# A change to a kernel

A Trainium2 kernel in raw Bass. Each change is traced through the code before it is run; then its result is given, and at the end why.

## The inputs

From the reference program:

~~~python
D_MODEL = 1024
BATCH = 1
SEQ = 512
DEPTH = 2
N_ATTN_HEADS = 4
QK_NOPE_DIM = 128
QK_ROPE_DIM = 64
QK_HEAD_DIM = QK_NOPE_DIM + QK_ROPE_DIM
V_HEAD_DIM = 128
Q_RANK = 256
KV_RANK = 128
ATTN_WIDTH = N_ATTN_HEADS * V_HEAD_DIM
ROPE_THETA = 10000.0
Q_BLOCK = 128
CONV_CH = 512
CONV_WIDTH = 31
CONV_PAD = CONV_WIDTH // 2
D_MIX = ATTN_WIDTH + CONV_CH
IN_WIDTH = Q_RANK + KV_RANK + QK_ROPE_DIM + 2 * CONV_CH
N_EXPERTS = 16
CAPACITY_FACTOR = 2
EXPERT_FF = 1024
N_MOD = 6
EPS = 1e-6
DEPTH_2 = 1
N_MEM = 256
CHUNK = 128
A_GROUPS = 8
A_WIDTH = 1024
A_GROUP_DIM = A_WIDTH // A_GROUPS
B_HEADS = 10
B_WIDTH = 1280
B_HEAD_DIM = B_WIDTH // B_HEADS
CONV_WIDTH_2 = 4
LRU_C = 8.0
C_HEADS = 4
C_HEAD_DIM = 256
C_WIDTH = C_HEADS * C_HEAD_DIM
N_BRANCH = 3
IN_WIDTH_2 = 2 * A_WIDTH + 2 * B_WIDTH + C_WIDTH + N_BRANCH * D_MODEL
SPLIT_POINTS = (A_WIDTH, 2 * A_WIDTH, 2 * A_WIDTH + B_WIDTH, 2 * A_WIDTH + 2 * B_WIDTH,
                2 * A_WIDTH + 2 * B_WIDTH + C_WIDTH)
def setup_inputs(seed=0):
    out = dict(first_inputs(seed))
    for name, value in second_inputs(seed + 1).items():
        if name != "x":
            out[name + "_2"] = value
    return out
def setup_inputs(seed=0):
    import zlib
    import numpy as np
    out = dict(_drawn_inputs(seed))
    spreads = {}
    factors = {'q_latent_g': 8.0,
     'kv_latent_g': 3.834,
     'q_head_g': 7.658,
     'k_head_g': 7.41,
     'conv_b': 5.205,
     'conv_norm_b': 8.0}
    for name, (base, spread) in spreads.items():
        noise = np.random.default_rng([zlib.crc32(name.encode()), seed]).standard_normal(out[name].shape)
        drawn = base * np.exp(spread * noise) if base else spread * noise
        out[name] = __import__('jax').numpy.asarray(drawn.astype(out[name].dtype))
    for name, factor in factors.items():
        out[name] = (out[name] * factor).astype(out[name].dtype)
    return out
~~~

## The kernel

This version passes the check below. Parts that the changes do not touch are left out, as marked.

~~~python
import math
from contextlib import ExitStack
import concourse.bass as bass
from concourse import mybir
F32 = mybir.dt.float32
I32 = mybir.dt.int32
ALU = mybir.AluOpType
ACT = mybir.ActivationFunctionType
AX_X = mybir.AxisListType.X
P = 128
D = 1024
KT = D // P
S = 512
TT = S // P
DEPTH = 2
N_MOD = 6
HEADS, NOPE, ROPE, VD = 4, 128, 64, 128
QK = NOPE + ROPE
Q_RANK, KV_RANK = 256, 128
CONV_CH, TAPS = 512, 31
CT = CONV_CH // P
PAD = TAPS // 2
YW = S + 2 * PAD
EXPERTS, CAP = 16, 64
PAIRS = EXPERTS // 2
# ... lines 26 to 28 left out
HALF = 512
# ... lines 30 to 35 left out
TWO_PI_C = 2 * PI - TWO_PI_A - TWO_PI_B
ROUND = 1.5 * 2.0 ** 23
# ... lines 38 to 43 stand in the diff
    def __init__(self, engine, semaphore):
        self.engine, self.semaphore, self.count = engine, semaphore, 0
# ... lines 46 to 48 left out
    def settle(self):
        self.engine.wait_ge(self.semaphore, self.count)
def input_columns():
    first = Q_RANK + KV_RANK + ROPE
    return [c0 + c * P for c in range(CT) for c0 in (first + CONV_CH, first)] + [0, P, Q_RANK, Q_RANK + KV_RANK]
def input_weights(region, i):
    if i < 2 * CT:
        at = (i + 8) % 12 * KT * P
        return region[:, at:at + KT * P].rearrange("p (k n) -> p k n", k=KT)
    first = Q_RANK + KV_RANK + ROPE
# ... lines 59 to 64 stand in the diff
    return region[:, 0:TT * D].rearrange("p (k n) -> p k n", k=KT)
def ada_landed(c, n):
# ... lines 67 to 70 left out
def load_rows(sp, A, M, n, ahead):
    rowsA, rowsB = vector_rows(M)
    def at(name):
        return A[name][bass.ds(n, 1)]
    row = 0
# ... lines 76 to 81 left out
    for r, name in ((QRG, "q_head_g"), (KRG, "k_head_g")):
        sp.dma_start(rowsA[r:r + 1, :].rearrange("p (a n) -> p a n", a=2),
                     at(name)[:, NOPE:QK].unsqueeze(1).to_broadcast([1, 2, ROPE])).then_inc(ahead["rows"], 16)
    sp.dma_start(rowsB[0:TAPS * CT, :], at("conv_w").rearrange("a t (c p) -> (a t c) p", p=P)).then_inc(ahead["rows"], 16)
def load_ada(sp, A, M, n, c, ahead):
    w_ada = A["w_ada"][bass.ds(n, 1)].rearrange("a (k p) n -> p (a k) n", p=P)
    sp.dma_start(ada_place(M, c), w_ada[:, :, HALF * c:HALF * (c + 1)]).then_inc(ahead["ada"][c], 16)
def load_input(sp, A, M, n, ahead):
# ... lines 90 to 97 stand in the diff
    c_rows, ones = M["one_hot_T"][:, 0:P], M["ones"]
    tables = M["ring"][:, TT * D + S:TT * D + 3 * S]
    cos, sin = tables[:, 0:S], tables[:, S:2 * S]
    pos_i = M["ring"][:, TT * D:TT * D + S].bitcast(I32)
# ... lines 102 to 104 left out
        sem(n) for n in ("x_turned", "c_turned", "x_kept", "c_act", "ones_set"))
    angle_ready, p_step, p_act = sem("angle_ready"), sem("p_step"), sem("p_act")
    with nc.Block() as block:
        @block.sync
        def _(sp):
            sp.dma_start(const[:], A["const"]).then_inc(const_in, 16)
            sp.dma_start(pos_i, A["positions"].to_broadcast([P, S])).then_inc(pos_in, 16)
            sp.dma_start(c_rows[0:KT, :], A["c"].rearrange("a (t p) -> (a t) p", p=P)).then_inc(c_in, 16)
            for t in range(TT):
                sp.dma_start(x_tok[:, t], A["x"][0, t * P:(t + 1) * P]).then_inc(x_in[t], 16)
# ... lines 115 to 121 stand in the diff
        def _(pe):
            pe.wait_ge(const_in, 16)
            pe.wait_ge(c_in, 16)
            pe.transpose(ps[:, 7, 0:KT], c_rows[0:KT, :], ident[0:KT, 0:KT]).then_inc(c_turned, 1)
# ... lines 126 to 172 left out
def layer(nc, A, sem, M, l, ahead):
    ps, const, xT, ring, scr = M["ps"], M["const"], M["xT"], M["ring"], M["scr"]
    ident, rot = const[:, C_IDENT:C_IDENT + P], const[:, C_ROT:C_ROT + P]
    eps = const[:, C_EPS6:C_EPS6 + 1]
    slot_row, slot_col = const[:, C_SLOT:C_SLOT + P], const[:, C_PSLOT:C_PSLOT + 1]
    ones = M["ones"]
    pair = const[:, C_PAIR:C_PAIR + 3 * GROUP // 2]
    cos, sin = ring[:, TABLES:TABLES + S], ring[:, TABLES + S:TABLES + 2 * S]
    hy, h_tok, one_hot_T = M["hy"], M["h_tok"], M["one_hot_T"]
# ... lines 182 to 185 left out
    vec, convw, mod, smod = (M[n] for n in ("vec", "convw", "mod", "smod"))
    CHUNK = TT * D
    ada = [ada_place(M, i) for i in ADA_PLACES]
# ... lines 189 to 194 left out
    first = Q_RANK + KV_RANK + ROPE
    in_cols = input_columns()
    IN_TILES = len(in_cols)
    w_in, w_in_low = ([input_weights(M[n], i) for i in range(IN_TILES)] for n in ("ring", "ring_r"))
# ... lines 199 to 206 left out
    chunk = [ring[:, i * CHUNK:(i + 1) * CHUNK].rearrange("p (k n) -> p k n", k=4) for i in range(6)]
# ... lines 208 to 217 left out
    sqs, acc, sig, krg = cut(one_hot_T, 0, 11), cut(one_hot_T, 11, 4), one_hot_T[:, 15 * HALF:16 * HALF], M["krg"]
# ... lines 219 to 224 left out
    root, head_rms, kd = M["krg"][:, 0:P], rin[:, 2, :], rin[:, 3, :]
# ... lines 226 to 236 left out
    rowsT_done, vec_ready, ada_in = sem("rowsT_done"), sem("vec_ready"), ahead["ada"]
# ... lines 238 to 241 left out
        sem(n) for n in ("w_in_split", "w_in_ready", "h_split", "h_low_ready", "prod_ready", "prod_used", "w_out_split", "w_out_ready", "mix_split", "mix_ready"))
# ... lines 243 to 246 left out
        sem(n) for n in ("qk_mm", "qk_ev", "rot_mm", "roped", "head_ss", "head_root", "head_cols", "kd_ready", "kb_mm", "qk_ready"))
    s_done, nm_ready, exp_done, prob_ready, t_done, pt_ev, pv_done, pv_ev = (
        sem(n) for n in ("s_done", "nm_ready", "exp_done", "prob_ready", "t_done", "pt_ev", "pv_done", "pv_ev"))
    conv_dve, cmean, cdev, csq, cvar, croot, cinv, cbc, cnorm, cmix = (
        sem(n) for n in ("conv_dve", "cmean", "cdev", "csq", "cvar", "croot", "cinv", "cbc", "cnorm", "cmix"))
    wout_done, x1_ready = sem("wout_done"), sem("x1_ready")
    r_mm, rT_kept, r_done, r_sub, r_exp, aff_ready, affT_done, htok_mm, htok_ev, rank_ready, rankT_done = (
        sem(n) for n in ("r_mm", "rT_kept", "r_done", "r_sub", "r_exp", "aff_ready", "affT_done", "htok_mm", "htok_ev", "rank_ready", "rankT_done"))
    chunk_in, early_in = [sem(f"chunk_in{i}") for i in range(6)], [sem(f"early_in{i}") for i in range(EARLY)]
    xe_kept, xeT_mm = sem("xe_kept"), sem("xeT_mm")
    chunk_used, s_built, xe_mm, xe_ready, st_mm, st_free, sg_ready, hid_ready, hidT_mm, hidT_ready, ye_free = (
        sem(n) for n in ("chunk_used", "s_built", "xe_mm", "xe_ready", "st_mm", "st_free", "sg_ready", "hid_ready", "hidT_mm", "hidT_ready", "ye_free"))
    ye_hi_ready, ye_lo_ready, out_done, x2_ready = (sem(n) for n in ("ye_hi_ready", "ye_lo_ready", "out_done", "x2_ready"))
# ... lines 260 to 267 left out
    def at(name):
        return A[name][bass.ds(l, 1)]
    with nc.Block() as block:
        @block.sync
        def _(sp):
            w_ada = at("w_ada").rearrange("a (k p) n -> p (a k) n", p=P)
            w = at("w_in").rearrange("a (k p) n -> p (a k) n", p=P)
            def ada_chunk(c):
# ... lines 276 to 281 stand in the diff
                    for i in (2 * piece, 2 * piece + 1):
                        sp.dma_start(w_in[i], w[:, :, in_cols[i]:in_cols[i] + P]).then_inc(w_in_in[piece], 16)
                else:
                    sp.wait_ge(ahead["tables"], 16)
                    sp.dma_start(ring[:, CHUNK:CHUNK + KT * first].rearrange("p (k n) -> p k n", k=KT), w[:, :, 0:first]).then_inc(w_in_in[piece], 16)
# ... lines 287 to 320 left out
            with sp.If(l < DEPTH - 1):
                after, used = (l + 1) % DEPTH, 6 * EXPERTS
                for c in range(3):
                    sp.wait_ge(chunk_used, used - (5 - c))
# ... lines 325 to 332 stand in the diff
            pool.memset(w_r[:, :, EXPERTS:GROUP], 0.0)
# ... lines 334 to 336 left out
            for c, taps in POOL_TAPS.items():
# ... lines 338 to 355 left out
        def _(pe):
            def grouped_sum(bank, col, x, start, stop):
                for g in range(TT):
                    mm = pe.matmul(ps[GROUP * g:GROUP * (g + 1), bank, col:col + P], ones[:, 0:GROUP], x[:, g * P:(g + 1) * P], start=start, stop=stop)
                return mm
            def broadcast(bank, x):
                for g in range(TT):
                    first = ident[:, GROUP * g:GROUP * g + 1].to_broadcast([P, P])
# ... lines 364 to 635 left out
            expert(EXPERTS - 2, False)
            pe.wait_ge(xe_ready, EXPERTS)
# ... lines 638 to 643 stand in the diff
                for kt in range(KT):
# ... lines 645 to 648 left out
                    act.activation(scr[:, kt % 4, :], xT[:, kt, :], ACT.Square).then_inc(n_sq, 1)
                act.wait_ge(n_ss, KT * (k + 1))
                act.activation(root, ps[:, 6 - 6 * k, 0:P], ACT.Sqrt, bias=eps, scale=1.0 / D).then_inc(n_root, 1)
            def modulate(k, shift):
                for kt in range(KT):
                    act.wait_ge(n_xn, KT * k + kt + 1)
                    act.activation(hT[:, kt, :], hT[:, kt, :], ACT.Identity, bias=mod[:, shift + kt:shift + kt + 1],
                                   scale=smod[:, KT * k + kt:KT * k + kt + 1]).then_inc(h_ready, 1)
# ... lines 657 to 662 stand in the diff
                if c >= 4:
                    act.wait_ge(ada_cols, c - 3)
                act.activation(ada_row[c % 4], ps[:, bank, 0:P], ACT.Copy).then_inc(ada_rows, 1)
            def w_in_split_tile(i):
                if i in (0, 2):
                    act.wait_ge(ahead["w_in"][i // 2], 32 * (l + 1))
# ... lines 669 to 677 left out
            def conv_products():
                n = 0
                for c, taps in POOL_TAPS.items():
                    for t in range(taps):
                        w, src = convw[:, t * CT + c:t * CT + c + 1], ypad[:, c, t:t + S]
# ... lines 683 to 821 left out
        def _(dve):
# ... lines 823 to 1005 left out
            def pair_of_experts(n, first, last):
                for r in range(2):
# ... lines 1008 to 1010 left out
                    rows = slice(CAP * r, CAP * (r + 1))
# ... lines 1012 to 1025 left out
def memory(nc, ctx):
    M = dict(ps=ctx.enter_context(nc.psum_tensor("ps", [P, 8, 512], F32)))
    with nc.sbuf_tensor("xT_r", [P, KT, S], FR) as rounded:
        M["xT_r"] = rounded
    for name, shape in dict(xT=[P, KT, S], const=[P, C_ALL], ones=[P, P]).items():
        M[name] = ctx.enter_context(nc.sbuf_tensor(name, shape, F32))
    return M
def memory1(nc, ctx, M):
    M = dict(M)
    shared = dict(hy=[P, 2 * KT * S], h_tok=[P, TT * D], one_hot_T=[P, EXPERTS * S], ring=[P, 6 * TT * D])
    with ExitStack() as rounded:
        halves = dict(ring=[P, 3 * TT * D], ring2=[P, 3 * TT * D])
        for name, shape in {**shared, **halves}.items():
            M[name + "_r"] = rounded.enter_context(nc.sbuf_tensor(name + "_r", shape, FR))
    for name, shape in dict(
        **shared, scr=[P, 4, S],
        krg=[P, S], c_col=[P, KT], vec=[P, NVEC], convw=[P, TAPS * CT],
        mod=[P, N_MOD * KT], smod=[P, 2 * KT], stat=[P, 112],
        lg=[P, TT, EXPERTS], aff=[P, TT, EXPERTS], rankT=[P, TT, EXPERTS], top8=[EXPERTS, 8],
        sel_e=[EXPERTS, P], gcol=[P, 1],
    ).items():
        M[name] = ctx.enter_context(nc.sbuf_tensor(name, shape, F32))
# ... lines 1048 to 1050 left out
GROUPS_A = 8
B_W, B_HEADS, TAPS_B = 1280, 10, 4
C_HEADS, C_DIM = 4, 256
A_W, C_W = 1024, C_HEADS * C_DIM
# ... lines 1055 to 1057 left out
LRU_C = 8.0
Z_U, Z_V, Z_X, Z_G, Z_Q, Z_M = 0, A_W, 2 * A_W, 2 * A_W + B_W, 2 * A_W + 2 * B_W, 2 * A_W + 2 * B_W + C_W
SLOTS, SLOT = 4, KT * 2 * P
O_BANKS = (2, 3, 4, 5, 6, 7, 1, 0)
V_SLOTS, U_SLOTS = (1, 2, 3, 4), (5, 6, 7, 8)
GROUP_CHUNKS = 3 * PER_GROUP
AHEAD = 2
# ... lines 1065 to 1071 stand in the diff
    flat, u, v, ob, wT, vec, lru = (M[n] for n in ("tmp", "u", "v", "ob", "wT", "vec2", "lru"))
    tmp = flat[:, 0:10 * S].rearrange("p (k n) -> p k n", k=10)
    y, small = M["y"], M["small"]
    raw, w_low, w_high = ([M[name][:, i * SLOT:(i + 1) * SLOT] for i in range(SLOTS)] for name in ("raw", "raw_r", "w_high"))
    x_high, x_low = M["x_high"], M["xT_r"]
    act_high, u_low, ob_low, y_low, v_high = M["act_high"], M["u_r"], M["ob_r"], M["y_r"], M["v_r"]
    y_high = v_high[:].rearrange("p (k n) -> p k n", k=KT)
# ... lines 1079 to 1085 stand in the diff
    bv_row, lvg_row, lvb_row, bs_row = (row_in_y[:, i * D:(i + 1) * D] for i in range(4))
    w_s = ob[:, 0:GROUPS_A // 2, 2 * P:4 * P].rearrange("p a (b s) -> p a b s", b=2)
    spatial_out = [row_in_y[:, i * S:(i + 1) * S] for i in range(2)]
    padded = S + TAPS_B - 1
# ... lines 1090 to 1092 left out
    gate_sg = [tmp[:, 8 + i, :] for i in range(2)]
    mem_tok = flat[:, 0:MT * D].rearrange("p (t d) -> p t d", t=MT)
    memT = flat[:, 2048:2048 + KT * MEM].rearrange("p (k m) -> p k m", k=KT)
    kT = v[:, 0:KT * MEM].rearrange("p (k m) -> p k m", k=KT)
    vm = v[:, 2048:2048 + MT * C_W].rearrange("p (t d) -> p t d", t=MT)
# ... lines 1098 to 1106 stand in the diff
    l_inv, l_bc = sem("l_inv"), sem("l_bc")
    l_sum, l_dev, l_sq, l_ss, l_root, l_norm, l_ready = (sem(n) for n in ("l_sum", "l_dev", "l_sq", "l_ss", "l_root", "l_norm", "l_ready"))
    bz_mm, bz_ev, xc_ready, bg_mm, bg_ev, at_ready, m2_ready, mult_ready, ob_ready, lru_ready, pads_zero = (
        sem(n) for n in ("bz_mm", "bz_ev", "xc_ready", "bg_mm", "bg_ev", "at_ready", "m2_ready", "mult_ready", "ob_ready", "lru_ready", "pads_zero"))
    lru_exp = sem("lru_exp")
    ws_turned, ws_kept, wT_ready = sem("ws_turned"), sem("ws_kept"), sem("wT_ready")
    v_mm, v_biased, v_gelu, v_var, v_root, v_ready, u_mm, u_ready, sp_mm, oa_ready = (
        sem(n) for n in ("v_mm", "v_biased", "v_gelu", "v_var", "v_root", "v_ready", "u_mm", "u_ready", "sp_mm", "oa_ready"))
    mz_mm, m_mm, m_sg, m_y, zc_kept = sem("mz_mm"), sem("m_mm"), sem("m_sg"), sem("m_y"), sem("zc_kept")
    mem_var, mem_root, mem_norm, memT_mm, memT_ready, kv_mm, kv_ready, q_mm, q_ready = (
        sem(n) for n in ("mem_var", "mem_root", "mem_norm", "memT_mm", "memT_ready", "kv_mm", "kv_ready", "q_mm", "q_ready"))
    cs_done, cnm_ready, cexp_done, cdiag_ready, ct_done, cpt_ev, cpv_done, oc_ready = (
        sem(n) for n in ("cs_done", "cnm_ready", "cexp_done", "cdiag_ready", "ct_done", "cpt_ev", "cpv_done", "oc_ready"))
    ax_ready, wo_mm, wo_used = sem("ax_ready"), sem("wo_mm"), sem("wo_used")
    d2_step, a2_step = sem("d2_step"), sem("a2_step")
    def cols(name, c0, n=2 * P):
# ... lines 1123 to 1129 stand in the diff
        last_use.append((used, count))
    CH_H, CH_V, CH_U = {}, {}, {}
    for h in range(B_HEADS):
        CH_H[h] = len(chunks)
        chunk(two("w_in_2", Z_X, B_W, h * P), bz_mm, 2 * h + 2)
# ... lines 1135 to 1164 left out
    for n in range(4):
        chunk(cols("w_o_2", 2 * P * n), wo_mm, 2 * n + 2)
    CH_E = len(chunks)
    def slot_of(tensors, i):
        src = chunks[i]
        k, n = src.shape[1], math.prod(src.shape[2:])
        return tensors[i % SLOTS][:, 0:k * n].rearrange("p (k n) -> p k n", k=k)
    sizes = [16 * (2 if len(src.shape) == 4 else 1) for src in chunks]
    def landed(i):
        return sum(sizes[i % SLOTS:i + 1:SLOTS])
# ... lines 1175 to 1193 stand in the diff
                else:
                    for a in range(2):
                        sp.dma_start(dst[:, :, a * P:(a + 1) * P], src[:, :, a, :]).then_inc(slot_in[i % SLOTS], 16)
        @block.gpsimd
        def _(pool):
            for i in range(2):
                zero = pool.memset(xpad[i][:, 0:TAPS_B - 1], 0.0)
            zero.then_inc(pads_zero, 1)
            for dst, src in ((bv_row, A["b_in_2"][:, Z_V:Z_V + A_W]), (lvg_row, A["ln_v_g_2"]), (lvb_row, A["ln_v_b_2"]),
                             (bs_row, A["b_s_2"].rearrange("a g t -> a (g t)"))):
                pool.dma_start(dst, src.to_broadcast([P, D])).then_inc(bc_in, 16)
# ... lines 1205 to 1210 stand in the diff
            for i in range(CH_MA, CH_E):
                low(i, slot_of(w_low, i), slot_of(raw, i), slot_of(w_high, i))
        @block.tensor
        def _(pe):
            def passes(out, terms, ready=None):
                for n, (s_high, s_low, m_high, m_low) in enumerate(terms):
# ... lines 1217 to 1230 left out
            def turn_vectors():
                pe.wait_ge(rows_in2, 16 * 15)
                pe.transpose(ps[:, 6, 0:NV1], rows1[0:NV1, :], ident[0:NV1, 0:NV1]).then_inc(rows_turned, 1)
                pe.transpose(ps[:, 7, 0:NV2 - NV1], rows2[0:NV2 - NV1, :], ident[0:NV2 - NV1, 0:NV2 - NV1]).then_inc(rows_turned, 1)
            def norm_sum(x, kt):
                return pe.matmul(ps[:, 0, :], ones[:], x[:, kt, :], start=(kt == 0), stop=(kt == KT - 1))
            def layer_norm(k, x):
                for kt in range(KT):
                    pe.wait_ge(l_sq, KT * k + kt + 1)
# ... lines 1240 to 1256 stand in the diff
                i = 2 * h + part
# ... lines 1258 to 1266 left out
            def v_tiles(n):
                pe.wait_ge(w_ready, CH_V[n] + 1)
                h, l = slot_of(w_high, CH_V[n]), slot_of(w_low, CH_V[n])
                for t in range(TT):
                    i, rows = TT * n + t, slice(t * P, (t + 1) * P)
# ... lines 1272 to 1420 left out
        def _(act):
            step = Steps(act, a2_step)
            for a in range(GROUPS_A // 2):
                act.dma_start(w_s[:, a], A["w_s_2"][0, 2 * a:2 * a + 2].rearrange("g t s -> t g s")).then_inc(ws_in, 16)
            act.dma_start(w_a, A["w_a_2"][0].rearrange("h i j -> i h j")).then_inc(wab_in, 16)
            act.dma_start(w_x, A["w_x_2"][0].rearrange("h i j -> i h j")).then_inc(wab_in, 16)
            def col(n):
                return vec[:, n:n + 1]
            split = [0]
            def ahead(i):
                while split[0] <= min(i + AHEAD, CH_E - 1):
                    n = split[0]
                    act.wait_ge(slot_in[n % SLOTS], landed(n))
                    act.activation(slot_of(w_high, n), slot_of(raw, n), ACT.Copy).then_inc(w_split, 1)
                    split[0] += 1
            def layer_norm(k, x, gain, bias, last=None):
                for kt in range(KT):
                    act.wait_ge(l_dev, KT * k + kt + 1)
# ... lines 1439 to 1446 stand in the diff
                    ahead(1 - AHEAD)
                    act.wait_ge(vec2_ready, 2)
                for kt in range(KT):
                    act.wait_ge(l_norm, KT * k + kt + 1)
# ... lines 1451 to 1459 stand in the diff
                if k >= 1:
                    act.wait_ge(ob_ready, k)
                step(act.activation(rr, ps[:, 6, :], ACT.Sigmoid, bias=col(V_BA + k)))
                act.activation(ii, ps[:, 7, :], ACT.Sigmoid, bias=col(V_BX + k)).then_inc(bg_ev, 1)
                step.settle()
                act.wait_ge(lru_ready, 2)
# ... lines 1466 to 1470 left out
            def u_high(g):
                act.wait_ge(oa_ready, g + 1)
                act.activation(act_high[:, g, :], u[:, g, :], ACT.Copy).then_inc(u_split, 1)
            for h in range(B_HEADS):
# ... lines 1475 to 1477 left out
                if h >= 2:
# ... lines 1479 to 1484 stand in the diff
                if h >= 1:
                    head_root(h - 1)
                if h == V_SLOTS[-1] + 2:
                    act.wait_ge(v_var, TT)
                    act.activation(small[:, 16:20], small[:, 8:16].rearrange("p (t s) -> p t s", s=2)[:, :, 1], ACT.Sqrt, bias=eps).then_inc(v_root, 1)
# ... lines 1490 to 1604 left out
        def _(dve):
            step = Steps(dve, d2_step)
            def col(n):
                return vec[:, n:n + 1]
            def vectors():
                dve.wait_ge(rows_turned, 1)
# ... lines 1611 to 1627 stand in the diff
                for n in range(KT + 3):
# ... lines 1629 to 1631 left out
                    if kt < 0:
                        continue
# ... lines 1634 to 1662 stand in the diff
                    dve.wait_ge(w_split, n + 1)
                    dve.tensor_tensor(slot_of(w_low, n), slot_of(raw, n), slot_of(w_high, n).bitcast(F32), ALU.subtract).then_inc(w_ready, 1)
                    next_low[0] += 1
            def head_conv(h):
                dve.wait_ge(bz_ev, 2 * h + 1)
                if h >= 2:
                    dve.wait_ge(bg_mm, h - 1)
                x, src = xc[h % 2], xpad[h % 2]
                for t in range(TAPS_B):
                    w = col(V_CW + t * B_HEADS + h)
# ... lines 1673 to 1705 left out
            def positions(g):
# ... lines 1707 to 1709 left out
                step(dve.tensor_tensor(s.rearrange("p (c t) -> p c t", c=TT), ps[:, g % 2, :].rearrange("p (c t) -> p c t", c=TT),
                                       bs_row[:, g * P:(g + 1) * P].unsqueeze(1).to_broadcast([P, TT, P]), ALU.add))
                step.settle()
                dve.tensor_tensor(u[:, g, :], u[:, g, :], s, ALU.mult).then_inc(oa_ready, 1)
# ... lines 1714 to 1720 stand in the diff
                if last:
                    for g in (0, 1):
                        positions(g)
                if h >= 1:
# ... lines 1725 to 1730 stand in the diff
                    for g in (0, 1):
# ... lines 1732 to 1830 left out
            for kt in range(KT):
                dve.tensor_tensor(xT[:, kt, :], x_low[:, kt, :].bitcast(F32), x_high[:, kt, :].bitcast(F32), ALU.add).then_inc(x_whole, 1)
            for dt in range(KT):
                dve.wait_ge(ax_ready, dt + 1)
                dve.wait_ge(wo_mm, dt + 1)
                dve.tensor_tensor(xT[:, dt, :], ps[:, 2 + dt % 4, :], xT[:, dt, :], ALU.add).then_inc(wo_used, 1)
# ... lines 1837 to 1843 stand in the diff
def group_tile(n):
# ... lines 1845 to 1851 left out
    return out
# ... lines 1853 to 1859 stand in the diff
    raw, low, high = ([M[name][:, i * SLOT:(i + 1) * SLOT] for i in range(RING)] for name in ("ring3", "ring3_r", "ring3_high"))
# ... lines 1861 to 1865 left out
    at, V = 0, {}
# ... lines 1867 to 1885 left out
    l_dev, l_sq, l_ss, l_root, l_inv, l_bc, l_norm, l_ready = (sem(n) for n in ("r_dev", "r_sq", "r_ss", "r_root", "r_inv", "r_bc", "r_norm", "r_ready"))
    gl_mm, glT_kept, g_mm, g_sub, g_exp, e_sub, e_exp = (sem(n) for n in ("gl_mm", "glT_kept", "g_mm", "g_sub", "g_exp", "e_sub", "e_exp"))
    group_ready, count_mm, tg_ready, disp_ready, disp_mm, idx_ready, dest_ready = (
        sem(n) for n in ("group_ready", "count_mm", "tg_ready", "disp_ready", "disp_mm", "idx_ready", "dest_ready"))
    row_mm, row_kept, rows_out, hot0_ready = sem("row_mm"), sem("row_kept"), sem("rows_out"), sem("hot0_ready")
    slot_in = [sem(f"ring3_in{i}") for i in range(RING)]
    chunk_used, w_split, w_ready = sem("chunk_used3"), sem("w_split3"), sem("w_ready3")
# ... lines 1893 to 1895 left out
        sem(n) for n in ("sg_ready3", "hid_ready3", "hidT_mm3", "hidT_ready3", "hidT_low3", "y_kept"))
# ... lines 1897 to 1906 left out
    rows = A["rows"].rearrange("(t p) d -> t p d", p=P)
    with nc.Block() as block:
# ... lines 1909 to 2077 left out
                if n < UNITS and n % PER_GROUP == 2 and n // PER_GROUP + 1 < TILES:
                    turn_tokens(n // PER_GROUP + 1)
# ... lines 2080 to 2086 stand in the diff
                    act.wait_ge(l_ss, kt - 3)
                act.activation(tmp[:, kt % 4, :], xT[:, kt, :], ACT.Square).then_inc(l_sq, 1)
            act.wait_ge(l_ss, KT)
# ... lines 2090 to 2096 stand in the diff
                    act.activation(xtok[:, t, half * HALF:(half + 1) * HALF], ps[:, 4 + (2 * t + half) % 4, :], ACT.Copy).then_inc(row_kept, 1)
            act.wait_ge(gl_mm, 1)
            act.activation(V["lgT"], ps[:, 1, P:2 * P], ACT.Copy).then_inc(glT_kept, 1)
            keep_rows(0)
            act.wait_ge(g_sub, 1)
            act.activation(ex, ex, ACT.Exp).then_inc(g_exp, 1)
# ... lines 2103 to 2198 left out
                step(dve.tensor_scalar(hot[:, t, :], V["row"], pos[:, t:t + 1], None, ALU.is_equal))
# ... lines 2200 to 2279 left out
def memory3(nc, ctx, M):
    M = dict(M)
    shared = dict(ring3=[P, RING * SLOT])
    with ExitStack() as rounded:
        for name, shape in shared.items():
            M[name + "_r"] = rounded.enter_context(nc.sbuf_tensor(name + "_r", shape, FR))
    for name, shape in shared.items():
        M[name] = ctx.enter_context(nc.sbuf_tensor(name, shape, F32))
    for name, shape in dict(ring3_high=[P, RING * SLOT], xg_high=[P, 2, KT, P], xg_low=[P, 2, KT, P], hidT_high=[P, 2, 2, P], hidT_low=[P, 2, 2, P]).items():
        M[name] = ctx.enter_context(nc.sbuf_tensor(name, shape, FR))
    for name, shape in dict(xtok=[P, TT, D], route=[P, sum(ROUTE.values())], w_r2=[P, KT, GROUP], xg=[P, 2, D], yt=[P, 2, D], sg3=[P, 2, FF2],
                            hid3=[P, 2, FF2], hidT=[P, 2, 2, P], rows3=[P, 2 * D]).items():
        M[name] = ctx.enter_context(nc.sbuf_tensor(name, shape, F32))
    M["route_i"] = ctx.enter_context(nc.sbuf_tensor("route_i", [P, 3 * TILES], I32))
# ... lines 2294 to 2300 stand in the diff
    for name, shape in shared.items():
# ... lines 2302 to 2308 stand in the diff
    with ExitStack() as ctx:
        M = memory(nc, ctx)
        with ExitStack() as first:
            M1 = memory1(nc, first, M)
            ahead = prologue(nc, A, lambda name: ctx.enter_context(nc.semaphore(name)), M1)
            layer_sems = []
            def layer_sem(name):
                layer_sems.append(first.enter_context(nc.semaphore(name)))
                return layer_sems[-1]
            with nc.Fori(0, DEPTH) as l:
# ... lines 2319 to 2331 stand in the diff
                nc.gpsimd.sem_clear(range(n, next(m for m in range(n, 257) if m not in nums)))
            nc.all_engine_barrier()
        with ExitStack() as last:
            sparse(nc, A, lambda name: last.enter_context(nc.semaphore(name)), memory3(nc, last, M))
def constants():
# ... lines 2337 to 2341 left out
    for m in range(P):
        first = m % ROPE < half
# ... lines 2344 to 2351 left out
def kernel(**inputs):
# ... lines 2353 to 2357 left out
    arrays, A = {}, {}
    for name, value in [*inputs.items(), ("const", constants())]:
        a = _np.ascontiguousarray(value)
        arrays[f"in_{name}"] = a
        A[name] = nc.dram_tensor(f"in_{name}", a.shape, _mybir.dt.from_np(a.dtype), kind="ExternalInput").ap()
    A["rope"] = nc.dram_tensor("rope_tables", (P, 2 * S), F32, kind="Internal").ap()
    A["rows"] = nc.dram_tensor("token_rows", (S, D), F32, kind="Internal").ap()
    A["out"] = nc.dram_tensor("out_0", (1, S, D), F32, kind="ExternalOutput").ap()
    program(nc, A)
    return _run(nc, [arrays], core_ids=[0]).results[0]["out_0"]
~~~

## The check

Each version is built for the chip and then run in the instruction-level simulator with its race detector on. The run must end, and the outputs must be finite and agree with the reference within bounds. A version can fail by a data race, a semaphore race, a deadlock, NaN or inf, wrong values, a read of memory that it has not written, or a refusal by the build. The simulator fills memory that was never written with NaN and refuses most reads of bytes that still belong to an earlier tile.

## Change 1, to the kernel above

~~~diff
--- before.py
+++ after.py
@@ -38,6 +38,7 @@
 N1G, N2G, ADA, QLG, KVG, CB, CNG, CNB, QHG, KHG, QRG, KRG, NVEC = 0, 8, 16, 64, 66, 67, 71, 75, 79, 80, 81, 82, 83
 SHIFT1, SCALE1, GATE1, SHIFT2, SCALE2, GATE2 = (m * KT for m in range(N_MOD))
 C_IDENT, C_ROT, C_SLOT, C_PAIR, C_FREQ, C_PSLOT, C_EPS6, C_EPS5, C_ALL = 0, 128, 256, 384, 432, 433, 434, 435, 436
+C_L1G, C_L1B = C_ROT, C_ROT + KT
 GROUP = 32
 FR = mybir.dt.float32r
 class Steps:
@@ -59,6 +60,7 @@
     rest = region[:, TT * D:TT * D + KT * first].rearrange("p (k n) -> p k n", k=KT)
     c0 = input_columns()[i]
     return rest[:, :, c0:c0 + min(P, first - c0)]
+X_SUM = 4
 ADA_PLACES = (0, 1, 2, 3, 0, 1, 2, 0, 1, 2, 0, 1)
 def ada_place(M, i):
     region = M["h_tok"] if i == 3 else M["ring"][:, (3 + i) * TT * D:]
@@ -90,8 +92,36 @@
     w = A["w_in"][bass.ds(n, 1)].rearrange("a (k p) n -> p (a k) n", p=P)
     for i, c0 in enumerate(input_columns()[0:4]):
         sp.dma_start(input_weights(M["ring"], i), w[:, :, c0:c0 + P]).then_inc(ahead["w_in"][i // 2], 16)
+def two_columns(A, name, c0, step):
+    w = A[name][0].rearrange("(k p) n -> p k n", p=P)
+    return w[:, :, c0:c0 + 2 * step].rearrange("p k (a c) -> p k a c", a=2)
+def first_mixer_chunk(M, i):
+    return (M["h_tok"] if i < 2 else M["one_hot_T"])[:, (i % 2) * SLOT:(i % 2 + 1) * SLOT].rearrange("p (k n) -> p k n", k=KT)
+def load_mixer(sp, A, M, ahead):
+    h = 0
+    for i in range(SLOTS):
+        if i == 2:
+            src = A["w_in_2"][0].rearrange("(k p) n -> p k n", p=P)[:, :, Z_V:Z_V + 2 * P]
+            sp.dma_start(first_mixer_chunk(M, i), src).then_inc(ahead["slot_in"][i], 16)
+        else:
+            src = two_columns(A, "w_in_2", Z_X, B_W)[:, :, :, h * P:(h + 1) * P]
+            for a in range(2):
+                sp.dma_start(first_mixer_chunk(M, i)[:, :, a * P:(a + 1) * P], src[:, :, a, :]).then_inc(ahead["slot_in"][i], 16)
+            h += 1
+    rows1, rows2 = ahead["rows2"][:, 0:P], ahead["rows2"][:, P:2 * P]
+    row = 0
+    for name, n in (("b_in_2", 68), ("conv_b_2", 10), ("b_a_2", 10), ("b_x_2", 10), ("lam_2", 10)):
+        sp.dma_start(rows1[row:row + n, :], A[name].rearrange("a (k p) -> (a k) p", p=P)).then_inc(ahead["rows_in2"], 16)
+        row += n
+    sp.dma_start(rows2[0:40, :], A["conv_w_2"].rearrange("a t (c p) -> (a t c) p", p=P)).then_inc(ahead["rows_in2"], 16)
+    row = 40
+    for name in ("b_o_2", "ln_in_g_2", "ln_in_b_2", "ln_mem_g_2", "ln_mem_b_2", "ln1_g_2", "ln1_b_2", "ln2_g_2", "ln2_b_2"):
+        src = A[name] if len(A[name].shape) == 1 else A[name].rearrange("a d -> (a d)")
+        sp.dma_start(rows2[row:row + KT, :], src.rearrange("(k p) -> k p", p=P)).then_inc(ahead["rows_in2"], 16)
+        row += KT
 def prologue(nc, A, sem, M):
-    ahead = dict(tables=sem("tables_out"), rows=sem("ahead_rows"), ada=[sem(f"ada_in{i}") for i in range(4)], w_in=[sem(f"ahead_w_in{i}") for i in range(2)])
+    ahead = dict(tables=sem("tables_out"), rows=sem("ahead_rows"), ada=[sem(f"ada_in{i}") for i in range(4)], w_in=[sem(f"ahead_w_in{i}") for i in range(2)],
+                 slot_in=[sem(f"slot_in{i}") for i in range(SLOTS)], rows_in2=sem("rows_in2"), rows2=M["scr"][:, 3, 0:2 * P])
     ps, const, xT = M["ps"], M["const"], M["xT"]
     ident = const[:, C_IDENT:C_IDENT + P]
     x_tok, scr = M["ring"][:, 0:TT * D].rearrange("p (t d) -> p t d", t=TT), M["scr"]
@@ -115,7 +145,6 @@
             load_rows(sp, A, M, 0, ahead)
             for c in range(4):
                 load_ada(sp, A, M, 0, c, ahead)
-            load_input(sp, A, M, 0, ahead)
             sp.wait_ge(p_act, 2)
             sp.dma_start(A["rope"], tables).then_inc(ahead["tables"], 16)
         @block.tensor
@@ -276,6 +305,7 @@
                 before = max(b for b in range(c) if ADA_PLACES[b] == ADA_PLACES[c])
                 sp.wait_ge(ada_used, before + 1)
                 sp.dma_start(ada[c], w_ada[:, :, HALF * c:HALF * (c + 1)]).then_inc(ada_in[ADA_PLACES[c]], 16)
+            load_input(sp, A, M, l, ahead)
             ada_chunk(4)
             for piece, then in ((2, (5, 6)), (3, (7,)), (CT, range(8, 12))):
                 if piece < CT:
@@ -325,8 +355,9 @@
                     load_ada(sp, A, M, after, c, ahead)
                 sp.wait_ge(xe_mm, EXPERTS)
                 load_ada(sp, A, M, after, 3, ahead)
-                sp.wait_ge(chunk_used, used)
-                load_input(sp, A, M, after, ahead)
+            with sp.If(l > DEPTH - 2):
+                sp.wait_ge(st_mm, EXPERTS)
+                load_mixer(sp, A, M, ahead)
         @block.gpsimd
         def _(pool):
             pool.wait_ge(ada_used, 4)
@@ -638,6 +669,9 @@
             scatter(PAIRS - 2)
             expert(EXPERTS - 1, True, PAIRS - 2)
             scatter(PAIRS - 1)
+            for dt in range(KT):
+                pe.wait_ge(x2_ready, KT * (PAIRS - 1) + (dt + 1))
+                grouped_sum(X_SUM, 0, xT[:, dt, :], dt == 0, dt == KT - 1)
         @block.scalar
         def _(act):
             def norm(k, shift):
@@ -657,6 +691,7 @@
                     if k == 0:
                         act.wait_ge(h_ready, kt + 1)
                         act.activation(h_high[:, kt, :], hT[:, kt, :], ACT.Copy).then_inc(h_split, 1)
+            act.activation(root[:, 0:1], eps, ACT.Sqrt)
             norm(0, SHIFT1)
             def ada_kept(c, bank):
                 act.wait_ge(ada_used, c + 1)
@@ -1065,7 +1100,7 @@
 LIFT = 2.0 ** 60
 V_BIN, V_CB, V_BA, V_BX, V_LAM, NV1 = 0, 68, 78, 88, 98, 108
 V_CW, V_BO, V_LIG, V_LIB, V_LMG, V_LMB, V_L1G, V_L1B, V_L2G, V_L2B, NV2 = (108 + n for n in (0, 40, 48, 56, 64, 72, 80, 88, 96, 104, 112))
-def second(nc, A, sem, M):
+def second(nc, A, sem, M, ahead_of):
     ps, const, xT, ones = M["ps"], M["const"], M["xT"], M["ones"]
     ident = const[:, C_IDENT:C_IDENT + P]
     eps = const[:, C_EPS5:C_EPS5 + 1]
@@ -1079,7 +1114,7 @@
     ob_high = [v_high[:, h * S:(h + 1) * S] for h in range(KT)] + [M["wT_r"][:].rearrange("p g t -> p (g t)")[:, h * S:(h + 1) * S] for h in range(B_HEADS - KT)]
     memT_high = act_high[:].rearrange("p k n -> p (k n)")[:, 0:KT * MEM].rearrange("p (k m) -> p k m", k=KT)
     memT_low = M["tmp_r"][:, 2048:2048 + KT * MEM].rearrange("p (k m) -> p k m", k=KT)
-    rows1, rows2 = u[:, 0, 0:P], u[:, 1, 0:P]
+    rows1, rows2 = ahead_of["rows2"][:, 0:P], ahead_of["rows2"][:, P:2 * P]
     v3 = v[:].rearrange("p (t d) -> p t d", t=TT)
     w_a, w_x = ob[:, :, 0:P], ob[:, :, P:2 * P]
     row_in_y = y[:].rearrange("p k n -> p (k n)")
@@ -1098,9 +1133,10 @@
     prob = flat[:, 0:768].rearrange("p (i m) -> p i m", i=3)
     PT = flat[:, 768:1792].rearrange("p (c n) -> p c n", c=MT)
     diag = flat[:, 2048:2432].rearrange("p (i n) -> p i n", i=3)
-    rows_in2, rows_turned, vec2_ready, bc_in, wab_in, ws_in, mem_in = (
-        sem(n) for n in ("rows_in2", "rows_turned", "vec2_ready", "bc_in", "wab_in", "ws_in", "mem_in"))
-    slot_in = [sem(f"slot_in{i}") for i in range(SLOTS)]
+    rows_in2, slot_in = ahead_of["rows_in2"], ahead_of["slot_in"]
+    rows_turned, vec2_ready, bc_in, wab_in, ws_in, mem_in = (
+        sem(n) for n in ("rows_turned", "vec2_ready", "bc_in", "wab_in", "ws_in", "mem_in"))
+    mean_kept, mean_bc = sem("mean_kept"), sem("mean_bc")
     w_split, w_ready, x_split, x_ready, u_split, u_low_ready, ob_split, ob_low_ready, y_split, y_low_ready, x_whole = (
         sem(n) for n in ("w_split", "w_ready", "x_split", "x_ready", "u_split", "u_low_ready", "ob_split", "ob_low_ready", "y_split", "y_low_ready", "x_whole"))
     memT_split, memT_low_ready = (sem(n) for n in ("memT_split", "memT_low_ready"))
@@ -1123,7 +1159,7 @@
         w = A[name][0].rearrange("(k p) n -> p k n", p=P)
         return w[:, :, c0:c0 + n]
     def two(name, c0, step, at):
-        return cols(name, c0, 2 * step).rearrange("p k (a c) -> p k a c", a=2)[:, :, :, at:at + P]
+        return two_columns(A, name, c0, step)[:, :, :, at:at + P]
     chunks, last_use = [], []
     def chunk(src, used, count):
         chunks.append(src)
@@ -1175,19 +1211,10 @@
     with nc.Block() as block:
         @block.sync
         def _(sp):
-            row = 0
-            for name, n in (("b_in_2", 68), ("conv_b_2", 10), ("b_a_2", 10), ("b_x_2", 10), ("lam_2", 10)):
-                sp.dma_start(rows1[row:row + n, :], A[name].rearrange("a (k p) -> (a k) p", p=P)).then_inc(rows_in2, 16)
-                row += n
-            sp.dma_start(rows2[0:40, :], A["conv_w_2"].rearrange("a t (c p) -> (a t c) p", p=P)).then_inc(rows_in2, 16)
-            row = 40
-            for name in ("b_o_2", "ln_in_g_2", "ln_in_b_2", "ln_mem_g_2", "ln_mem_b_2", "ln1_g_2", "ln1_b_2", "ln2_g_2", "ln2_b_2"):
-                src = A[name] if len(A[name].shape) == 1 else A[name].rearrange("a d -> (a d)")
-                sp.dma_start(rows2[row:row + KT, :], src.rearrange("(k p) -> k p", p=P)).then_inc(rows_in2, 16)
-                row += KT
             for i, src in enumerate(chunks):
-                if i >= SLOTS:
-                    sp.wait_ge(*last_use[i - SLOTS])
+                if i < SLOTS:
+                    continue
+                sp.wait_ge(*last_use[i - SLOTS])
                 dst = slot_of(raw, i)
                 if len(src.shape) == 3:
                     sp.dma_start(dst, src).then_inc(slot_in[i % SLOTS], 16)
@@ -1205,6 +1232,8 @@
             def low(i, dst, src, high):
                 pool.wait_ge(w_split, i + 1)
                 pool.tensor_tensor(dst, src, high.bitcast(F32), ALU.subtract).then_inc(w_ready, 1)
+            for i in range(AHEAD):
+                low(i, slot_of(w_low, i), slot_of(raw, i), slot_of(w_high, i))
             pool.wait_ge(ws_kept, 2)
             pool.affine_select(out=wT[:], in_=wT[:], compare_op=ALU.is_ge, fill=0.0, base=0, pattern=[[0, GROUPS_A], [1, P]], channel_multiplier=-1).then_inc(wT_ready, 1)
             pool.wait_ge(w_ready, CH_MA)
@@ -1240,17 +1269,18 @@
                     for g in range(TT):
                         mm = pe.matmul(ps[GROUP * g:GROUP * (g + 1), 1, 0:P], ones[:, 0:GROUP], tmp[:, kt % 4, g * P:(g + 1) * P], start=(kt == 0), stop=(kt == KT - 1))
                     mm.then_inc(l_ss, 1)
-                if k == 0:
-                    turn_vectors()
                 pe.wait_ge(l_inv, k + 1)
                 pe.wait_ge(l_dev, KT * (k + 1))
                 for g in range(TT):
                     first = ident[:, GROUP * g:GROUP * g + 1].to_broadcast([P, P])
                     mm = pe.matmul(ps[:, 0, g * P:(g + 1) * P], first, tmp[:, 4, 0:P], start=True, stop=True)
                 mm.then_inc(l_bc, 1)
-            for kt in range(KT):
-                mm = norm_sum(xT, kt)
-            mm.then_inc(l_sum, 1)
+            pe.wait_ge(mean_kept, 1)
+            for g in range(TT):
+                first = ident[:, GROUP * g:GROUP * g + 1].to_broadcast([P, P])
+                mm = pe.matmul(ps[:, 0, g * P:(g + 1) * P], first, tmp[:, 5, 0:P], start=True, stop=True)
+            mm.then_inc(mean_bc, 1)
+            turn_vectors()
             layer_norm(0, xT)
             pe.wait_ge(vec2_ready, 2)
             def head_tile(h, part):
@@ -1439,8 +1469,6 @@
                     if kt >= 4:
                         act.wait_ge(l_ss, KT * k + kt - 3)
                     act.activation(tmp[:, kt % 4, :], x[:, kt, :], ACT.Square).then_inc(l_sq, 1)
-                if k == 0:
-                    ahead(-AHEAD)
                 act.wait_ge(l_ss, KT * (k + 1))
                 act.activation(tmp[:, 4, 0:P], ps[:, 1, 0:P], ACT.Sqrt, bias=eps, scale=1.0 / D).then_inc(l_root, 1)
                 if k == 0:
@@ -1451,9 +1479,9 @@
                     act.activation(x[:, kt, :], x[:, kt, :], ACT.Identity, bias=col(bias + kt), scale=col(gain + kt)).then_inc(l_ready, 1)
                     act.wait_ge(l_ready, KT * k + kt + 1)
                     act.activation(x_high[:, kt, :], x[:, kt, :], ACT.Copy).then_inc(x_split, 1)
+            act.activation(tmp[:, 4, 0:1], eps, ACT.Sqrt)
+            ahead(-AHEAD)
             layer_norm(0, xT, V_LIG, V_LIB)
-            act.wait_ge(lru_ready, 1)
-            act.activation(lru[:, 1, :], lru[:, 0, :], ACT.Exp, scale=-1.0).then_inc(lru_exp, 1)
             act.wait_ge(pads_zero, 1)
             def head_factors(k):
                 act.wait_ge(bg_mm, k + 1)
@@ -1479,6 +1507,9 @@
                     act.wait_ge(xc_ready, h - 1)
                 act.activation(xpad[h % 2][:, TAPS_B - 1:], ps[:, 2 + (2 * h) % 4, :], ACT.Identity, bias=col(V_BIN + Z_X // P + h)).then_inc(bz_ev, 1)
                 ahead(CH_H[h])
+                if h == 0:
+                    act.wait_ge(lru_ready, 1)
+                    act.activation(lru[:, 1, :], lru[:, 0, :], ACT.Exp, scale=-1.0).then_inc(lru_exp, 1)
                 if h == B_HEADS - 1:
                     for g in (0, 1):
                         u_high(g)
@@ -1611,17 +1642,18 @@
                 dve.tensor_copy(vec[:, 0:NV1], ps[:, 6, 0:NV1]).then_inc(vec2_ready, 1)
                 dve.wait_ge(rows_turned, 2)
                 dve.tensor_copy(vec[:, NV1:NV2], ps[:, 7, 0:NV2 - NV1]).then_inc(vec2_ready, 1)
+                dve.tensor_copy(const[:, C_L1G:C_L1G + 2 * KT], ps[:, 7, V_L1G - NV1:V_L1G - NV1 + 2 * KT]).then_inc(vec2_ready, 1)
                 dve.wait_ge(vec2_ready, 2)
                 lam = vec[:, V_LAM:V_LAM + B_HEADS]
                 step(dve.tensor_scalar(lru[:, 4, :], lam, -1.0, None, ALU.mult))
                 step.settle()
                 dve.tensor_tensor(lru[:, 0, :], lam, lru[:, 4, :], ALU.max).then_inc(lru_ready, 1)
             def layer_norm(k, x):
-                dve.wait_ge(l_sum, k + 1)
+                dve.tensor_scalar(tmp[:, 5, 0:P], ps[:, X_SUM, 0:P], 1.0 / D, None, ALU.mult).then_inc(mean_kept, 1)
+                dve.wait_ge(mean_bc, 1)
                 for kt in range(KT):
-                    dve.scalar_tensor_tensor(x[:, kt, :], ps[:, 0, :], -1.0 / D, x[:, kt, :], ALU.mult, ALU.add).then_inc(l_dev, 1)
-                if k == 0:
-                    vectors()
+                    dve.tensor_tensor(x[:, kt, :], x[:, kt, :], ps[:, 0, :], ALU.subtract).then_inc(l_dev, 1)
+                vectors()
                 dve.wait_ge(l_root, k + 1)
                 dve.reciprocal(tmp[:, 4, 0:P], tmp[:, 4, 0:P]).then_inc(l_inv, 1)
                 dve.wait_ge(l_bc, k + 1)
@@ -1634,29 +1666,30 @@
                     dve.wait_ge(x_split, KT * k + kt + 1)
                     dve.tensor_tensor(x_low[:, kt, :], x[:, kt, :], x_high[:, kt, :].bitcast(F32), ALU.subtract).then_inc(x_ready, 1)
             layer_norm(0, xT)
-            e, s, s2, acc = lru[:, 1, :], lru[:, 2, :], lru[:, 3, :], lru[:, 5, :]
-            dve.wait_ge(lru_exp, 1)
-            step(dve.tensor_scalar(s, e, 2.0, None, ALU.add))
-            step.settle()
-            step(dve.reciprocal(s, s))
-            step.settle()
-            step(dve.tensor_tensor(s, s, e, ALU.mult))
-            step.settle()
-            step(dve.tensor_tensor(s2, s, s, ALU.mult))
-            step(dve.memset(acc, 2.0 / 19))
-            for n in range(17, 0, -2):
+            def decay():
+                e, s, s2, acc = lru[:, 1, :], lru[:, 2, :], lru[:, 3, :], lru[:, 5, :]
+                dve.wait_ge(lru_exp, 1)
+                step(dve.tensor_scalar(s, e, 2.0, None, ALU.add))
                 step.settle()
-                step(dve.tensor_tensor(acc, acc, s2, ALU.mult))
+                step(dve.reciprocal(s, s))
                 step.settle()
-                step(dve.tensor_scalar(acc, acc, 2.0 / n, None, ALU.add))
-            step.settle()
-            step(dve.tensor_tensor(acc, acc, s, ALU.mult))
-            step.settle()
-            step(dve.scalar_tensor_tensor(acc, lru[:, 4, :], 0.0, acc, ALU.max, ALU.add))
-            step.settle()
-            step(dve.tensor_scalar(s, acc, -LRU_C, None, ALU.mult))
-            dve.tensor_scalar(s2, acc, LRU_C, None, ALU.mult).then_inc(lru_ready, 1)
-            next_low = [0]
+                step(dve.tensor_tensor(s, s, e, ALU.mult))
+                step.settle()
+                step(dve.tensor_tensor(s2, s, s, ALU.mult))
+                step(dve.memset(acc, 2.0 / 19))
+                for n in range(17, 0, -2):
+                    step.settle()
+                    step(dve.tensor_tensor(acc, acc, s2, ALU.mult))
+                    step.settle()
+                    step(dve.tensor_scalar(acc, acc, 2.0 / n, None, ALU.add))
+                step.settle()
+                step(dve.tensor_tensor(acc, acc, s, ALU.mult))
+                step.settle()
+                step(dve.scalar_tensor_tensor(acc, lru[:, 4, :], 0.0, acc, ALU.max, ALU.add))
+                step.settle()
+                step(dve.tensor_scalar(s, acc, -LRU_C, None, ALU.mult))
+                dve.tensor_scalar(s2, acc, LRU_C, None, ALU.mult).then_inc(lru_ready, 1)
+            next_low = [AHEAD]
             def low(i):
                 while next_low[0] <= min(i + AHEAD, CH_MA - 1):
                     n = next_low[0]
@@ -1714,7 +1747,7 @@
             def u_rest(k):
                 dve.wait_ge(u_split, k + 1)
                 dve.tensor_tensor(u_low[:, k, :], u[:, k, :], act_high[:, k, :].bitcast(F32), ALU.subtract).then_inc(u_low_ready, 1)
-            low(1 - AHEAD)
+            dve.wait_ge(w_ready, AHEAD)
             dve.wait_ge(bc_in, 64)
             for h in range(B_HEADS):
                 last = h == B_HEADS - 1
@@ -1725,6 +1758,8 @@
                     head_square(h - 1)
                 head_conv(h)
                 low(CH_H[h])
+                if h == 0:
+                    decay()
                 if last:
                     for g in (2, 3):
                         positions(g)
@@ -1837,7 +1872,7 @@
 TILES = TT + EXP_GROUPS - 1
 UNITS = TILES * PER_GROUP
 RING = 7
-PLAIN = (0, 1, 2)
+PLAIN = (0, 1, 2, 3)
 ROUTE = dict(bg=20, lgT=P, gl=TT * 20, ex=16, gpad=28, a=64, b=16, c=16, d=16, top=4, rest=4, ptop=4, prio=4, thr=4, i128=6, irow=7,
              ng=4, cmp=16, tiles=4, tend=4, cmp7=21, tgf=7, toff=4, sl=16, slot=4, ge=24, tidx=4, pos=4, oht=28, vals=24, mov=168,
              dsp=42, df=7, row=P, upper=P, hot=TT * P, hot0=TT * P, stats=12, mv=2, rstd=1)
@@ -1853,7 +1888,7 @@
 def is_split(kind, n):
     return kind != "down" or n % PER_GROUP not in PLAIN
 def sparse(nc, A, sem, M):
-    ps, const, xT, ones, vec = M["ps"], M["const"], M["xT"], M["ones"], M["vec2"]
+    ps, const, xT, ones = M["ps"], M["const"], M["xT"], M["ones"]
     ident = const[:, C_IDENT:C_IDENT + P]
     eps = const[:, C_EPS5:C_EPS5 + 1]
     tmp, xtok, small, w_g = M["ring3"][:, 0:5 * S].rearrange("p (k n) -> p k n", k=5), M["xtok"], M["route"], M["w_r2"]
@@ -2080,7 +2115,7 @@
         @block.scalar
         def _(act):
             def col(n):
-                return vec[:, n:n + 1]
+                return const[:, n:n + 1]
             for kt in range(KT):
                 act.wait_ge(l_dev, kt + 1)
                 if kt >= 4:
@@ -2090,7 +2125,7 @@
             act.activation(tmp[:, 4, 0:P], ps[:, 1, 0:P], ACT.Sqrt, bias=eps, scale=1.0 / D).then_inc(l_root, 1)
             for kt in range(KT):
                 act.wait_ge(l_norm, kt + 1)
-                act.activation(xT[:, kt, :], xT[:, kt, :], ACT.Identity, bias=col(V_L1B + kt), scale=col(V_L1G + kt)).then_inc(l_ready, 1)
+                act.activation(xT[:, kt, :], xT[:, kt, :], ACT.Identity, bias=col(C_L1B + kt), scale=col(C_L1G + kt)).then_inc(l_ready, 1)
             def keep_rows(t):
                 for half in range(2):
                     act.wait_ge(row_mm, 2 * t + half + 1)
@@ -2294,7 +2329,7 @@
     return M
 def memory2(nc, ctx, M):
     M = dict(M)
-    shared = dict(wT=[P, GROUPS_A, P], raw=[P, SLOTS * SLOT], u=[P, KT, S], ob=[P, B_HEADS, S], y=[P, KT, S], v=[P, TT * D], tmp=[P, 8 * S + 2 * (S + TAPS_B - 1)])
+    shared = dict(u=[P, KT, S], y=[P, KT, S], raw=[P, SLOTS * SLOT], wT=[P, GROUPS_A, P], ob=[P, B_HEADS, S], v=[P, TT * D], tmp=[P, 8 * S + 2 * (S + TAPS_B - 1)])
     with ExitStack() as rounded:
         for name, shape in shared.items():
             M[name + "_r"] = rounded.enter_context(nc.sbuf_tensor(name + "_r", shape, FR))
@@ -2302,7 +2337,7 @@
         M[name] = ctx.enter_context(nc.sbuf_tensor(name, shape, F32))
     for name, shape in dict(w_high=[P, SLOTS * SLOT], x_high=[P, KT, S], act_high=[P, KT, S]).items():
         M[name] = ctx.enter_context(nc.sbuf_tensor(name, shape, FR))
-    for name, shape in dict(lru=[P, 6, B_HEADS], small=[P, 112]).items():
+    for name, shape in dict(lru=[P, 6, B_HEADS], small=[P, 112], vec2=[P, NV2]).items():
         M[name] = ctx.enter_context(nc.sbuf_tensor(name, shape, F32))
     return M
 def program(nc, A):
@@ -2319,13 +2354,12 @@
                 layer(nc, A, layer_sem, M1, l, ahead)
                 nc.gpsimd.sem_clear(range(layer_sems[0].num, layer_sems[-1].num + 1))
                 nc.all_engine_barrier()
-        M["vec2"] = ctx.enter_context(nc.sbuf_tensor("vec2", [P, NV2], F32))
         second_sems = []
         with ExitStack() as mixer:
             def second_sem(name):
                 second_sems.append(mixer.enter_context(nc.semaphore(name)))
                 return second_sems[-1]
-            second(nc, A, second_sem, memory2(nc, mixer, M))
+            second(nc, A, second_sem, memory2(nc, mixer, M), ahead)
             nums = sorted(x.num for x in second_sems)
             starts = [n for n in nums if n - 1 not in nums]
             for n in starts:
~~~

### Trace

1. Hunks in order.
   - `C_L1G, C_L1B` alias const columns 128..143. `X_SUM = 4` names a PSUM bank.
   - New `load_mixer` fills h_tok, one_hot_T and scr[:,3,0:256]. The semaphores slot_in and rows_in2 move to the prologue.
   - `load_input` leaves the prologue and the layer tail for the layer head. A tail `If(l > DEPTH - 2)` waits on st_mm.
   - PE sums xT into bank 4 at the layer end. ACT gets early one-element Sqrt calls.
   - `second` drops its first loads, gets mean_kept and mean_bc, gives chunks 0 and 1's low parts to Pool, and moves `turn_vectors` and `decay`.
   - PLAIN grows to four. `sparse` reads gains from const. memory2 is reordered and takes vec2.

2. Does `raw` in memory2 lie where `load_mixer` writes? Both memories start after xT, const and ones, because vec2 no longer sits in between. In floats, memory1 has hy 0..8192, h_tok 8192..12288, one_hot_T 12288..20480. memory2 has u 0..4096, y 4096..8192, raw 8192..16384. SLOT is 8·2·128 = 2048, so raw slots 0 and 1 are h_tok and slots 2 and 3 are one_hot_T[0:4096]. `first_mixer_chunk` gives exactly this.

3. Do the preloaded chunks match the consumer's? Chunk 0 is head 0 and chunk 1 is head 1. `V_SLOTS = (1, 2, 3, 4)` fits a V chunk third and head 2 fourth, as the loader has it; the inserting lines are left out. Head columns are 2048..4608 split as (a c), the same function that `two` now calls. The two-part chunks add 32 to slot_in and the V chunk 16, which is `sizes`. SP then skips i < 4, and i = 4 waits last_use[0]. The counters are allocated before the layer semaphores, so the layer's clear does not reach them.

4. Where do rows1 and rows2 live once scr is freed? scr starts at 8192+4096+8192+24576 = 45056, so row 3 begins at 46592 and the rows end at 46848. In memory2: wT ends 17408, ob 22528, v 26624, tmp 31750, w_high 39942, x_high 44038, act_high 48134. The rows sit in act_high at about 2554..2810. `memT_high` uses act_high 0..2048 only. `u_high` writes all of it, but waits oa_ready, far behind vec2_ready. The DMA count is 5+1+9 = 15, and `pe.wait_ge(rows_in2, 16 * 15)` stands before the transposes. The bytes survive.

5. SBUF space is near the limit. Base 4096+436+128 = 4660 floats; memory2 48134+60+112+220 = 48526. The sum is 53186 floats, 212744 bytes, against about 212,800. The margin is under 100 bytes before padding. The same set of tensors was live before, with vec2 in the outer context, so the move adds no bytes; padding per tensor is the same set too. memory3 loses vec2. This fits.

6. Can the tail loads overwrite live data? h_tok was already reloaded after xe_mm in the other branch. For one_hot_T and scr[:,3] the guard is `sp.wait_ge(st_mm, EXPERTS)`. The lines that increment st_mm and the scatter's operands are left out, so neither the reachability of 16 nor the last reads can be closed. This is the main open risk.

7. Layer head: tiles 0..3 go to ring offsets (i+8)%12·1024, that is 8192..12288. Tables end at 5632 and ada regions start at 12288. Each w_in semaphore gets 32 per layer, matching `32 * (l + 1)`. The previous layer's experts are behind the barrier. The dropped `chunk_used` wait guarded only this load.

8. Bank 4: PE waits x2_ready 56+dt+1, so dt = 0 waits 57 and dt = 7 waits 64. Each dt's xT is final when summed. The four groups write four different quadrants, and `start` is true only at dt = 0, so by the Trainium skill's PSUM page (a first_mm clears bank × quadrant) no group clears another. Could DVE still be reading bank 4 for a later dt when dt = 0 is written? The scatter's banks are left out; not resolved. The last matmul has no increment. DVE reads the bank in the next block, behind Block ends and `nc.all_engine_barrier()`; those are what must order it.

9. New mean: DVE scales the sum to tmp[:,5,0:P]. Row 32g+j holds the mean of tokens 128g..128g+127. PE waits mean_kept, and the ident column 32g broadcasts row 32g into bank 0 columns 128g. DVE waits mean_bc 1, then subtracts with one PSUM input, which the PSUM page allows. The later l_bc write to bank 0 waits l_dev 8. Values agree with the old form.

10. `turn_vectors` now precedes PE's square sums. It needs only the row DMAs. DVE runs `vectors` after all l_dev increments; ACT and PE proceed on l_dev meanwhile. No cycle.

11. Third vec2_ready increment: waits ask for 2, met by the first two copies of one engine in order. Does the third copy still read bank 7 when PE reuses it? PE passes layer_norm only after l_inv, from a reciprocal behind that copy in DVE's FIFO. Rows 80..95 of rows2 are ln1 gain and bias (40, 48, 56, 64, 72 precede), so const 128..143 is right. ident (0..127) and eps (434, 435) are disjoint; rot served the layers, and reads of it elsewhere are not printed. `sparse` reads them behind the block.

12. w_ready order: Pool does chunks 0 and 1 after w_split 1 and 2, which ACT issues through `ahead(-AHEAD)` (index 0) and `ahead(1 - AHEAD)` (index 1). DVE's `dve.wait_ge(w_ready, AHEAD)` precedes its own first increment with next_low = 2, so counts never mix. Pool does not wait for anything before this but its own queue.

13. Moved decay, h = 0: ACT writes bz_ev, runs ahead(0) to chunk 2, waits lru_ready 1 (from `vectors`), then lru_exp. DVE does head_conv(0), low(0) with w_split 3, then decay. lru_ready 2 is first awaited in head_factors, behind decay and xc_ready. `e, s, s2, acc` are local; later printed lines do not name them outside. No circular wait.

14. Early Sqrt calls write one element of root and of tmp[:,4], rewritten by the same FIFO engine after l_ss or n_ss, which hang on later ACT squares. That orders the pair.

15. PLAIN with 3 makes one more down unit per tile unsplit. The users of `is_split` are mostly left out; the predicate derives from the tuple. If PER_GROUP is 4, no down is split, and no printed line then fails. `vec` in `sparse` appears only in the changed `col`.

16. Weighing: every printed hand-off closes. The riskiest closed access is the rows read through freed scr bytes, closed by the 16·15 wait and act_high's late write. Open are the layer-tail reuse of one_hot_T and scr under st_mm and bank 4 against the scatter's readers; either would show as a data race first. The forecast is a pass, with that race as the alternative.

Verdict before the run: it passes the check (chance of passing: 73 in 100).

### Result

The version read memory that it had not written, or went out of bounds.

~~~text
RuntimeError: Attempt to read data for sbuf tensor raw (id: 42) accessed memory that's potentially conflicting with
  - h_tok (line 1082, 
~~~

## Trying a fix

The message, cut after `h_tok (line 1082`, says that a read through `raw` met bytes still held by `h_tok`; 42 is `raw`'s id, 1082 belongs to `h_tok`. `load_mixer` now fills chunks 0 and 1 through `h_tok`, 2 and 3 through `one_hot_T`. ACT's `ahead(-AHEAD)` then reads chunk 0 through `slot_of(raw, n)`. Both start at float 8192, so the address is right but the name differs. The removed loads wrote `raw` itself. A repair can give the first four chunks the views that wrote them. `slot_of` is the place, as ACT's copies and the subtracts of Pool and DVE all use it; `one_hot_T` has the same slip. Later chunks are written through `raw`. The rows already use `scr`'s view, and w_low and w_high are written before they are read.

~~~diff
--- before.py
+++ after.py
@@ -122,5 +122,6 @@
 def prologue(nc, A, sem, M):
     ahead = dict(tables=sem("tables_out"), rows=sem("ahead_rows"), ada=[sem(f"ada_in{i}") for i in range(4)], w_in=[sem(f"ahead_w_in{i}") for i in range(2)],
-                 slot_in=[sem(f"slot_in{i}") for i in range(SLOTS)], rows_in2=sem("rows_in2"), rows2=M["scr"][:, 3, 0:2 * P])
+                 slot_in=[sem(f"slot_in{i}") for i in range(SLOTS)], rows_in2=sem("rows_in2"), rows2=M["scr"][:, 3, 0:2 * P],
+                 first_chunks=[first_mixer_chunk(M, i) for i in range(SLOTS)])
     ps, const, xT = M["ps"], M["const"], M["xT"]
     ident = const[:, C_IDENT:C_IDENT + P]
@@ -1205,4 +1206,6 @@
         src = chunks[i]
         k, n = src.shape[1], math.prod(src.shape[2:])
+        if tensors is raw and i < SLOTS:
+            return ahead_of["first_chunks"][i]
         return tensors[i % SLOTS][:, 0:k * n].rearrange("p (k n) -> p k n", k=k)
     sizes = [16 * (2 if len(src.shape) == 4 else 1) for src in chunks]
~~~

Each of the first four chunks is then read through the tensor its DMA wrote, with the same address and the shape KT by 2·P. No count or space total changes, and the low parts still replace the same bytes through `raw_r`. The tail loads under `st_mm`, and bank 4 against left-out readers, are still not closed by reading. Those remain the chief risks, and a pass is more likely. Chance of passing: 80 in 100.

The patched version passed the check.

The run confirms that the view that wrote the first four chunks satisfies the check; the patched version was not run on a chip. The patch only quiets the check: instructions, bytes, waits and counts stay the same, and no overlap or part of the change is given up. The printed readers of these chunks, ACT's copies and the subtracts of Pool and DVE, could instead choose the view at their own calls. The pass shows no race at the layer tail or bank 4 in this check.

## Why change 1 failed

The deciding rule is the check's: most reads of bytes that still belong to an earlier tile are refused. The result shows that a finished load and a met wait do not transfer ownership; a write under the reader's name does. In the earlier passing kernel, SP loaded every chunk into `slot_of(raw, i)`, under the reader's name.

The repair changes the handle, not the bytes, and silences the check rather than curing a wrong value. By the address arithmetic a chip would read the loaded weights: only the checker objects. This failing version on a chip: not run.

The trace in hindsight. Step 2 is true of the addresses: `first_mixer_chunk` does give them. It stopped short in taking that as enough, without asking under which tensor the bytes were written. Step 3 left the same gap: it checked chunk order, columns, counts and semaphore lifetime, not the handle. The contrast was printed: `rows1, rows2` were moved to `ahead_of["rows2"]`, the handle the DMA wrote, so that read keeps the writer's name. Step 4's conclusion about their bytes stands.

Step 16's "every printed hand-off closes" is therefore false. Its two open risks, the `st_mm` guard and bank 4, are in the patched version too, and the check reported no race; this settles nothing about a chip. Step 13's "later printed lines do not name them outside" is also false as worded: the printed body of `positions` uses an `s`. That one is split into TT blocks of P columns, so it cannot be the ten-wide `lru` row, and the slip did no harm. The float offsets of steps 2 and 4 and the totals of step 5 recount correctly.

To carry over. When a load is moved into an earlier phase's buffer so that a later tensor at the same address finds it in place, check that each reader uses the handle the load wrote; equal addresses and a met semaphore do not satisfy this checker.
